# A change to a kernel

A Trainium2 kernel in Tile for eight cores. Each change is traced through the code before it is run; then its result is given, and at the end why.

## The inputs

From the reference program:

~~~python
D_MODEL = 1024
BATCH = 1
SEQ = 256
DEPTH = 2
N_MIXERS = 2
N_POOL_GROUPS = 4
POOL_GROUP = D_MODEL // N_POOL_GROUPS
POOL_WINDOWS = (2, 4, 8, 16)
N_HEADS = 16
QK_NOPE = 64
QK_ROPE = 32
V_HEAD = 64
Q_LORA = D_MODEL // 4
KV_LORA = D_MODEL // 8
ROPE_THETA = 10000.0
D_FF = 11 * D_MODEL // 4
Q_BLOCK = 128
EPS = 1e-6
N_MOD = 9
N_POOL_LAYERS = (DEPTH + 1) // 2
N_MLA_LAYERS = DEPTH // 2
ATTN_SCALE = (QK_NOPE + QK_ROPE) ** -0.5
kernel_name = "hybrid_pool_mla_macaron_encoder"
_drawn_inputs = setup_float32
def setup_float32(seed: int = 0) -> dict:
    key = jax.random.key(0)
    ks = jax.random.split(key, 20)
    n = jax.random.normal
    f32 = jnp.float32
    return {
        "x": n(ks[0], (BATCH, SEQ, D_MODEL), f32),
        "c": n(ks[1], (BATCH, D_MODEL), f32),
        "ada_w": n(ks[2], (DEPTH, D_MODEL, N_MOD * D_MODEL), f32) * (0.5 * D_MODEL ** -0.5),
        "ada_b": n(ks[3], (DEPTH, N_MOD * D_MODEL), f32) * 0.01,
        "norm_g": 1.0 + 0.05 * n(ks[4], (DEPTH, 6, D_MODEL), f32),
        "ffn_w_in": n(ks[5], (DEPTH, 2, D_MODEL, 2 * D_FF), f32) * D_MODEL ** -0.5,
        "ffn_w_out": n(ks[6], (DEPTH, 2, D_FF, D_MODEL), f32) * D_FF ** -0.5,
        "pool_w": n(ks[7], (N_POOL_LAYERS, N_POOL_GROUPS, POOL_GROUP, POOL_GROUP), f32) * POOL_GROUP ** -0.5,
        "pool_b": n(ks[8], (N_POOL_LAYERS, N_POOL_GROUPS, POOL_GROUP), f32) * 0.01,
        "pool_scale": 1.0 + 0.05 * n(ks[9], (N_POOL_LAYERS, D_MODEL), f32),
        "mla_w_in": n(ks[10], (N_MLA_LAYERS, D_MODEL, Q_LORA + KV_LORA + QK_ROPE), f32) * D_MODEL ** -0.5,
        "mla_q_norm": 1.0 + 0.05 * n(ks[11], (N_MLA_LAYERS, Q_LORA), f32),
        "mla_kv_norm": 1.0 + 0.05 * n(ks[12], (N_MLA_LAYERS, KV_LORA), f32),
        "mla_w_uq": n(ks[13], (N_MLA_LAYERS, Q_LORA, N_HEADS, QK_NOPE + QK_ROPE), f32) * Q_LORA ** -0.5,
        "mla_w_uk": n(ks[14], (N_MLA_LAYERS, KV_LORA, N_HEADS, QK_NOPE), f32) * KV_LORA ** -0.5,
        "mla_w_uv": n(ks[15], (N_MLA_LAYERS, KV_LORA, N_HEADS, V_HEAD), f32) * KV_LORA ** -0.5,
        "mla_w_o": n(ks[16], (N_MLA_LAYERS, N_HEADS * V_HEAD, D_MODEL), f32) * (N_HEADS * V_HEAD) ** -0.5,
    }
def setup_float32(seed=0):
    import zlib
    import numpy as np
    out = dict(_drawn_inputs(seed))
    spreads = {}
    factors = {'pool_b': 4.215, 'mla_q_norm': 5.6}
    for name, (base, spread) in spreads.items():
        noise = np.random.default_rng([zlib.crc32(name.encode()), seed]).standard_normal(out[name].shape)
        drawn = base * np.exp(spread * noise) if base else spread * noise
        out[name] = __import__('jax').numpy.asarray(drawn.astype(out[name].dtype))
    for name, factor in factors.items():
        out[name] = (out[name] * factor).astype(out[name].dtype)
    return out
def setup_inputs():
    return {k: jnp.asarray(v).astype(jnp.bfloat16) for k, v in setup_float32(0).items()}
~~~

## The kernel

This version passes the check below. Parts that the changes do not touch are left out, as marked.

~~~python
import math
import numpy as np
from concourse import mybir
import concourse.bass as bass
from concourse.masks import make_identity
ALU = mybir.AluOpType
AF = mybir.ActivationFunctionType
BF = mybir.dt.bfloat16
F32 = mybir.dt.float32
P = 128
NS = 2
TT = 256 // NS
T = TT // 8
HALO = 8
WIN = T + 2 * HALO
NCH = TT + 2 * HALO
NT = NS * T
DFF = 352
FT = ((0, 128), (128, 128), (256, 96))
POOL_WINDOWS = (2, 4, 8, 16)
SCALE = float((64 + 32) ** -0.5)
EPS = 1e-6
SET_LE = "natural_log_exp_and_others"
def input_shard_spec():
    return {"ffn_w_out": (None, None, ("core_a", "core_b", "hbm"), None)}
def _tables():
    inv = 1.0 / (10000.0 ** (np.arange(0, 32, 2, dtype=np.float32) / 32.0))
    ang = np.arange(256, dtype=np.float32)[:, None] * inv[None, :].astype(np.float32)
    cos, sin = np.cos(ang).astype(np.float32), np.sin(ang).astype(np.float32)
    ncol = 2 * NT + NS * 4 * T + NS * WIN
    tab = np.zeros((8, P, ncol), np.float32)
    for r in range(8):
# ... lines 33 to 35 left out
        tab[r, :, 0:NT] = np.tile(np.concatenate([c, c], 0), (4, 1))
        tab[r, :, NT:2 * NT] = np.tile(np.concatenate([-sn, sn], 0), (4, 1))
        o = 2 * NT
        for s in range(NS):
            t = s * TT + r * T + np.arange(T)
            for w in POOL_WINDOWS:
                hi = np.clip(t + w // 2, 0, 256)
                lo = np.clip(t - w // 2, 0, 256)
                tab[r, :, o:o + T] = (1.0 / (hi - lo).astype(np.float32))[None, :]
                o += T
        for s in range(NS):
            t = s * TT + r * T - HALO + np.arange(WIN)
            tab[r, :, o:o + WIN] = ((t >= 0) & (t < 256)).astype(np.float32)[None, :]
            o += WIN
    return tab.reshape(8 * P, ncol)
def bc(ap, dim, n):
    a = ap.unsqueeze(dim)
    shape = list(a.shape)
    shape[dim] = n
    return a.broadcast_to(shape)
PE, ACT, DVE = "PE", "ACT", "DVE"
GAP = {PE: 200, ACT: 150, DVE: 130}
class Thread:
    def __init__(self, gen, ready):
        self.gen, self.ready, self.want, self.done = gen, ready, None, False
class Driver:
    def __init__(self, warm=None):
        self.free = {PE: 0.0, ACT: 0.0, DVE: 0.0}
        self.warm = warm
        self.dma = 0.0
    def run(self, gens):
        threads = [Thread(g, 0.0) for g in gens]
        joins = {}
        def advance(i, th):
            while True:
                try:
                    w = th.gen.send(th.last) if getattr(th, "last", None) is not None else next(th.gen)
                except StopIteration:
                    th.done = True
                    return
                th.last = None
                if isinstance(w, (int, float)):
                    th.ready += w
                elif isinstance(w, tuple) and w[0] == "SEND":
                    self.dma = max(th.ready + 410, self.dma) + w[1]
                    th.ready = self.dma + 380
                elif isinstance(w, tuple) and w[0] == "LOAD":
                    self.dma = max(th.ready + 900, self.dma) + w[1]
                elif isinstance(w, tuple):
                    th.want = w
                    return
                elif isinstance(w, Thread):
                    th.want = w
                    return
                else:
                    t = Thread(w, th.ready)
                    threads.insert(threads.index(th) + 1, t)
                    advance(0, t)
                    th.last = t
        for th in list(threads):
            advance(0, th)
        while True:
            for th in list(threads):
                while not th.done and isinstance(th.want, Thread) and th.want.done:
                    th.ready = max(th.ready, th.want.ready)
                    advance(0, th)
            live = [th for th in threads if not th.done and not isinstance(th.want, Thread)]
            if not live:
                break
            th = min(live, key=lambda q: (max(q.ready, self.free[q.want[0]]) + (q.want[3] if len(q.want) > 3 else 0)))
            e, ns = th.want[0], th.want[1]
            start = max(th.ready, self.free[e])
            if e == PE and self.warm:
                idle = start - self.free[e]
                self.warm(int(max(0.0, idle - 100) * 0.65 / 131))
            self.free[e] = start + ns
            th.ready = start + (ns + GAP[e] if len(th.want) == 2 or th.want[2] else 0)
            advance(0, th)
def kernel(tc, ins, outs):
# ... lines 115 to 118 left out
    NTAB = tab_np.shape[1]
# ... lines 120 to 126 left out
    ):
        py = pg
        mod_r = [cst.tile([P, 8, 3], F32, name=f"modr{i}") for i in range(6)]
        NPC = 2
        CPP = 8 // NPC
        rv, hall = {}, {}
        for f in range(4):
            w = WIN if f == 0 else T
            for s in range(NS):
                for q in range(NPC):
                    rv[f, s, q] = cst.tile([P, 8, CPP, w], BF, name=f"rv{f}{s}{q}")
                if f > 0:
                    hall[f, s] = cst.tile([P, 8, 8, T], BF, name=f"hall{f}{s}")
        h0 = cst.tile([P, 8, 256 + 2 * HALO], BF, name="h0", tag="h0")
        h0v = [h0[:, :, HALO + s * TT:HALO + (s + 1) * TT] for s in range(NS)]
        ckr = cst.tile([P, 2, 8, NT], BF, name="ckr")
        oall = [[nc.dram_tensor(f"oall{i}", [8, T, 512], BF) for i in range(2)], [cst.tile([T, 8, 512], BF, name=f"oall1{i}") for i in range(2)]]
        shared = [t[:] if not isinstance(t, bass.AP) else t for t in [*mod_r, *rv.values(), *hall.values(), *h0v, ckr, *sum(oall, [])]]
        with tc.collective(replica_groups=groups, shared_outs=shared, sems=len(shared)) as cc, tc.manual_schedule():
            sems = iter(cc.sems)
            def gather(out, in_, pat):
                s = next(sems)
                inc = cc.remote_dma_broadcast_einops(out, in_, remote_sem=s, repeat=pat)
                cc.wait_inc(s, inc, acquire=[out])
            def alltoall(out, in_, pat):
                s = next(sems)
                inc = cc.remote_dma_broadcast_einops(out, in_, remote_sem=s, rearrange=pat)
                cc.wait_inc(s, inc, acquire=[out])
            def load(out, in_, gate=None):
                d = nc.sync.dma_start(out=out, in_=in_)
                if gate is not None:
                    tc.add_manual_dep(d.ins, gate.ins.name, mybir.DependencyInfo(mybir.DependencyClass.Sync, mybir.DependencyReason.DATA), reason="pace the loads")
            queue = []
            def later(cost, out, in_):
                queue.append((cost, out, in_))
            plan = {"m1": 4, "m2": 5, "h1": (3, 0), "m3": 4, "f1": (0, 4), "h2": (0, 0), "f2": (4, 0), "m4": 5}
            def pump(n, gate):
                total = 0
                for _ in range(n):
                    ns, out, in_ = queue.pop(0)
                    load(out, in_, gate)
                    gate = None
                    total += ns
                return "LOAD", total
            cin = cst.tile([27, P], BF, name="cin")
            load(cin[0:8, :], ins["c"][0].rearrange("(k p) -> k p", p=P))
            w2_0 = cst.tile([P, 3, 1024], BF, name="w2_0", tag="w2_0")
# ... lines 174 to 176 left out
            x_in = cst.tile([NT, 1024], BF, name="x_in")
            load(x_in[:], xd.rearrange("(s t) f -> s t f", s=NS)[:, bass.ds(pid * T, T), :])
            ada = [cst.tile([P, 8, 384], BF, name=f"ada{i}", tag=f"ada{i % 3}") for i in range(6)]
            def load_ada(i, fn=later):
                l, sub = i // 3, i % 3
                src = ins["ada_w"][l, :, bass.ds(pid * 384 + sub * 3072, 384)].rearrange("(k p) f -> p k f", p=P)
                fn(2383, ada[i][:], src)
            def now(cost, out, in_):
                load(out, in_)
            load_ada(0, now)
            gin = cst.tile([96, P], BF, name="gin")
            load(gin[:], ins["norm_g"].rearrange("l n (k p) -> (l n k) p", p=P))
            bin_ = [cst.tile([72, P], BF, name=f"bin{l}") for l in range(2)]
            for l in range(2):
                load(bin_[l][:], ins["ada_b"][l].rearrange("(k p) -> k p", p=P))
            tab = cst.tile([P, NTAB], F32, name="tab")
            x_halo = cst.tile([NS * 2 * HALO, 1024], BF, name="x_halo")
            def load_small(gate):
                load(tab[:], tab_d[bass.ds(pid * P, P), :], gate)
                near = xd[bass.ds(pid * T + T, HALO), :]
                near = bass.AP(near.tensor, near.offset, [[(TT - HALO - T) * 1024, 2], [1024, HALO], [1, 1024]])
                load(x_halo[0:2 * HALO, :], near)
                load(x_halo[2 * HALO:3 * HALO, :], xd[bass.ds((pid * T + 256 - HALO) % 256, HALO), :])
                load(x_halo[3 * HALO:4 * HALO, :], xd[bass.ds((pid * T + TT + T) % 256, HALO), :])
# ... lines 201 to 204 left out
            w1 = [cst.tile([P, 8, 2, DFF], BF, name=f"w1_{f}", tag=f"w1_{f % 2}") for f in range(4)]
            w2 = [w2_0] + [cst.tile([P, 3, 1024], BF, name=f"w2_{f}", tag=f"w2_{f % 2}") for f in range(1, 4)]
            def load_w1(f, g, fn=later):
                l, i = f // 2, f % 2
                src = ins["ffn_w_in"][l, i, :, bass.ds(pid * DFF + g * 2816, DFF)].rearrange("(k p) f -> p k f", p=P)
                for k in (0, 4):
                    fn(1093, w1[f][:, k:k + 4, g, :], src[:, k:k + 4, :])
            def load_w2(f, fn=later):
                l, i = f // 2, f % 2
                for t, (o, m) in enumerate(FT):
                    if f == 0 and t < 2:
                        continue
                    fn(800, w2[f][0:m, t, :], ins["ffn_w_out"][l, i, o:o + m, :])
            load_w1(0, 0)
            pump(2, None)
            load_w1(0, 1)
            load_w2(0)
            load_ada(1)
            load_ada(2)
            pw = cst.tile([P, 4, 2, 256], BF, name="pw", tag="pw")
# ... lines 225 to 228 left out
            win = cst.tile([P, 8, 416], BF, name="win")
            wuq = cst.tile([P, 2, 16, 96], BF, name="wuq")
            wuk = cst.tile([P, 16, 64], BF, name="wuk")
            wuv = cst.tile([P, 16, 64], BF, name="wuv")
            wo = cst.tile([P, 8, 1024], BF, name="wo")
# ... lines 234 to 250 left out
            ident = cst.tile([P, P], BF, name="ident")
            make_identity(nc, ident[:])
            wz = cst.tile([P, 512], BF, name="wz")
            nc.vector.memset(wz[:], 0.0)
            ones = {}
            for n in (1024, 256, 128):
                ones[n] = cst.tile([P, P], BF, name=f"ones{n}")
                nc.vector.memset(ones[n][:], 1.0 / n)
            eps = cst.tile([P, 1], F32, name="eps")
            nc.vector.memset(eps[:], EPS)
            one = cst.tile([P, 1], F32, name="one")
# ... lines 262 to 265 left out
            def warm(n):
                if n > 0:
                    ps = pwm.tile([P, 256], F32, name="ps_w", tag="w")
                    for _ in range(n):
                        nc.tensor.matmul(ps[:], lhsT=wz[:, 0:P], rhs=wz[:, 0:256], start=True, stop=True)
            prm = cst.tile([P, 268], F32, name="prm")
            C0, G0, B0 = 0, 28, 124
            ps = pt.tile([P, 8], BF, name="ps_c", tag="t")
            nc.tensor.transpose(ps[:], cin[0:8, :], ident[0:8, 0:8])
            cT = cst.tile([P, 8], BF, name="cT")
            cf32 = cst.tile([P, 8], F32, name="cf32")
            nc.scalar.activation(cf32[:], ps[:], AF.Exp, scale=-1.0)
            nc.scalar.activation(cf32[:], cf32[:], AF.Ln, bias=one[:])
            nc.scalar.activation(cf32[:], cf32[:], AF.Exp, scale=-1.0)
            nc.vector.tensor_tensor(out=cT[:], in0=cf32[:], in1=ps[:], op=ALU.mult)
            pool_s = prm[:, 16:24]
            qn_g, kv_g = prm[:, 24:26], prm[:, 26:27]
            def norm_g(l, n):
                return prm[:, G0 + (l * 6 + n) * 8:G0 + (l * 6 + n) * 8 + 8]
            def wait_dma(ns):
                yield "SEND", ns
            def mod_send(i):
                yield PE, 620
                ps = pt.tile([P, 3], F32, name="ps_mod", tag="t")
                for b in range(3):
                    for k in range(8):
                        nc.tensor.matmul(ps[:, b:b + 1], lhsT=ada[i][:, k, b * P:(b + 1) * P], rhs=cT[:, k:k + 1], start=(k == 0), stop=(k == 7))
                yield DVE, 68, True, 400
                loc = cst.tile([P, 3], F32, name=f"modl{i}")
                d = nc.vector.tensor_copy(out=loc[:], in_=ps[:])
                gather(mod_r[i][:], loc[:], "R p f -> S p R f")
                t = yield wait_dma(34)
                return d, t
            def mod_steps(i, use):
                d, t = yield from mod_send(i)
                if f"m{i}" in plan:
                    yield pump(plan[f"m{i}"], d)
                yield t
                yield use
                if i < 5:
                    yield DVE, 450, True, 200
                    mod_use(i)()
            mods = {}
            def mod_use(i, eng=None):
                eng = eng or nc.vector
                l, sub = i // 3, i % 3
                m = cst.tile([P, 24], F32, name=f"mod{i}")
                o = B0 + 72 * l + 24 * sub
                eng.tensor_tensor(out=m[:], in0=mod_r[i][:].rearrange("p r f -> p (r f)"), in1=prm[:, o:o + 24], op=ALU.add)
                a = cst.tile([P, 8], F32 if i else BF, name=f"moda{i}")
                eng.scalar_tensor_tensor(out=a[:], in0=m[:, 8:16], scalar=1.0, in1=norm_g(l, 2 * sub), op0=ALU.add, op1=ALU.mult)
                b = cst.tile([P, 8], BF, name=f"modb{i}")
                eng.tensor_copy(out=b[:], in_=m[:, 0:8])
                cf = cst.tile([P, 8], F32, name=f"modc{i}")
                mods[i] = (a, b, cf)
                def later_part():
                    eng.scalar_tensor_tensor(out=cf[:], in0=m[:, 16:24], scalar=1.0, in1=norm_g(l, 2 * sub + 1), op0=ALU.add, op1=ALU.mult)
                    if sub != 1:
                        eng.tensor_scalar(out=cf[:], in0=cf[:], scalar1=0.5, scalar2=None, op0=ALU.mult)
                return later_part
            MASK0 = 2 * NT + NS * 4 * T
            xw = cst.tile([P, 8, NS, WIN], F32, name="xw")
            xs = [xw[:, :, s, :] for s in range(NS)]
            xo = [xw[:, :, s, HALO:HALO + T] for s in range(NS)]
            ps_x = py.tile([P, 8, NT], BF, name="ps_x", tag="g")
# ... lines 331 to 333 left out
            sqx = cst.tile([P, 8, NT], BF, name="sqx")
            nc.scalar.activation(sqx[:], ps_x[:], AF.Square)
            ps = pt.tile([P, NT], F32, name="ps_x2", tag="t")
            for k in range(8):
                nc.tensor.matmul(ps[:], lhsT=ones[1024][:], rhs=sqx[:, k, :], start=(k == 0), stop=(k == 7))
            rx = cst.tile([P, NT], F32, name="rx")
            nc.scalar.activation(rx[:], ps[:], AF.Ln, bias=eps[:])
            nc.scalar.activation(rx[:], rx[:], AF.Exp, scale=-0.5)
            xr = cst.tile([P, 8, NT], BF, name="xr")
            nc.vector.tensor_tensor(out=xr[:], in0=ps_x[:], in1=bc(rx[:], 1, 8), op=ALU.mult)
            for s in range(NS):
                nc.scalar.copy(xo[s], ps_x[:, :, s * T:(s + 1) * T])
            g0 = mod_send(0)
            while True:
                try:
                    next(g0)
# ... lines 350 to 353 left out
            ps = pg.tile([P, 240], BF, name="ps_prm", tag="g")
# ... lines 355 to 362 left out
            for s in range(NS):
                hb = cst.tile([P, 8, T], BF, name=f"hb0{s}")
                nc.vector.tensor_tensor(out=hb[:], in0=xr[:, :, s * T:(s + 1) * T], in1=bc(ab0[:], 2, T), op=ALU.mult)
                d = nc.vector.tensor_tensor(out=hb[:], in0=hb[:], in1=bc(mods[0][1][:], 2, T), op=ALU.add)
                hbs.append(hb)
            for s, hb in enumerate(hbs):
                gather(h0v[s].rearrange("p c (R t) -> p c R t", R=8), hb[:], "R p c t -> S p c R t")
            pump(1, d)
            load_small(None)
            pump(2, None)
            rest0()
            warm(8)
            def late_setup():
                ps = pt.tile([P, 28], BF, name="ps_prm2", tag="t")
                yield PE, 60
                nc.tensor.transpose(ps[:, 0:27], cin[:], ident[0:27, 0:27])
                yield DVE, 93
                nc.vector.tensor_copy(out=prm[:, 0:27], in_=ps[:, 0:27])
                yield 2000
                yield PE, 300
                ps = pg.tile([P, 8, 4, HALO], BF, name="ps_h", tag="g")
                for j in range(8):
                    nc.tensor.transpose(ps[:, j, :, :].rearrange("p a t -> p (a t)"), x_halo[:, j * P:(j + 1) * P], ident[0:NT, 0:NT])
                for s in range(NS):
                    for a in range(2):
                        yield DVE, 135
                        lo = a * (HALO + T)
                        m = tab[:, MASK0 + s * WIN + lo:MASK0 + s * WIN + lo + HALO]
                        nc.vector.tensor_tensor(out=xw[:, :, s, lo:lo + HALO], in0=ps[:, :, (2, 0, 1, 3)[2 * s + a], :], in1=bc(m, 1, 8), op=ALU.mult)
                nc.gpsimd.tensor_copy(out=rcb[:].rearrange("p s g t -> p (s g t)"), in_=tab[:, 2 * NT:MASK0])
                nc.gpsimd.tensor_copy(out=pbb[:], in_=bc(prm[:, 8:16], 2, T))
                nc.gpsimd.tensor_tensor(out=s2[:], in0=pool_s, in1=pool_s, op=ALU.mult)
                nc.gpsimd.tensor_tensor(out=wones[:], in0=bc(s2[:], 2, P), in1=bc(ones[1024][:], 1, 8), op=ALU.mult)
            rcb = cst.tile([P, NS, 4, T], BF, name="rcb")
            pbb = cst.tile([P, 8, T], BF, name="pbb")
            wones = cst.tile([P, 8, P], BF, name="wones")
            s2 = cst.tile([P, 8], F32, name="s2_")
            def ffn_steps(f, s, pumps=(0, 0)):
                n = NCH if f == 0 else TT
                w = WIN if f == 0 else T
                act = wk.tile([P, 3, n], BF, name="act", tag=f"act{s}")
                order = [(0, 0), (1, 0), (0, 1), (1, 1), (2, 0), (2, 1)] if (f, s) == (0, 0) else [(t, g) for t in range(3) for g in range(2)]
                def silu(m, ps, sg, e):
                    yield ACT, 160
                    nc.scalar.activation(e[0:m, :], ps[0:m, :], AF.Exp, scale=-1.0)
                    yield ACT, 300
                    nc.scalar.activation(e[0:m, :], e[0:m, :], AF.Ln, bias=one[0:m, :])
                    yield ACT, 210
                    nc.scalar.activation(sg[0:m, :], e[0:m, :], AF.Exp, scale=-1.0)
                def keep(m, ps, gs):
                    yield 290
                    yield DVE, 200
                    nc.vector.tensor_copy(out=gs[0:m, :], in_=ps[0:m, :])
                def gated(t, m, ps, sg, th, gs, tg):
                    yield tg
                    yield DVE, 205
                    nc.vector.tensor_tensor(out=gs[0:m, :], in0=ps[0:m, :], in1=gs[0:m, :], op=ALU.mult)
                    yield th
                    yield DVE, 135
                    nc.vector.tensor_tensor(out=act[0:m, t, :], in0=gs[0:m, :], in1=sg[0:m, :], op=ALU.mult)
                def ups(ps, t, o, m, g, k0):
                    for k in range(k0, k0 + 4):
                        rhs = h0[:, k, s * TT:s * TT + NCH] if f == 0 else hall[f, s][:, :, k, :]
                        nc.tensor.matmul(ps[0:m, :], lhsT=w1[f][:, k, g, o:o + m], rhs=rhs, start=(k == 0), stop=(k == 7))
                ths, gates = [], {}
                for t, g in order:
                    o, m = FT[t]
                    for k0 in (0, 4):
                        yield PE, 4 * n * 0.51, False, 150
                        if k0 == 0:
                            ps = pg.tile([P, n], F32, name="ps_g", tag="g")
                        ups(ps, t, o, m, g, k0)
                        yield 4 * n * 0.51
                    if g == 0:
                        sg = wk.tile([P, n], BF, name="sg", tag=f"sg{s}{t % 2}")
                        gs = wk.tile([P, n], BF, name="gs", tag=f"gs{s}{t % 2}")
                        e = wk.tile([P, n], F32, name="e", tag=f"e{s}{t % 2}")
                        th = yield silu(m, ps, sg, e)
                        tg = yield keep(m, ps, gs)
                        gates[t] = (sg, th, gs, tg)
                    else:
                        ths.append((yield gated(t, m, ps, *gates[t])))
                def downs(ps, u, j, ts):
                    for t in ts:
                        m = FT[t][1]
                        nc.tensor.matmul(ps[:, u, :], lhsT=w2[f][0:m, t, j * P:(j + 1) * P], rhs=act[0:m, t, :], start=(t == 0), stop=(t == 2))
                def evac(q, c, nc_, ps, ys, on_act):
                    yield (ACT, 52 + 0.833 * nc_ * 8 * w) if on_act else (DVE, 67 + 133 * nc_ * w // 16)
                    src = ps[:]
                    if f == 0:
                        src = bass.AP(src.tensor, src.offset, [list(src.ap[0]), [n, nc_], [T, 8], [1, w]])
                    else:
                        src = src.rearrange("p c (s t) -> p c s t", t=T)
                    dst = ys[:, :, c:c + nc_, :].rearrange("p s c t -> p c s t")
                    last[q] = nc.scalar.copy(dst, src) if on_act else nc.vector.tensor_copy(out=dst, in_=src)
                last = {}
                def send(q, ys, ths):
                    for th in ths:
                        yield th
                    alltoall(rv[f, s, q][:], ys[:], "R p S c t -> S p R c t")
                    t = yield wait_dma(364 if w == T else 728)
                    if pumps[q]:
                        yield pump(pumps[q], last[q])
                    yield t
                snd = []
                for q in range(NPC):
                    ys = wk.tile([P, 8, CPP, w], BF, name="ys", tag=f"ys{s}{q}")
                    ev, first = [], {}
                    if q == 0:
                        yield ths[0]
                        yield ths[1]
                        for c, nc_ in ((0, 2), (2, 1)):
                            yield PE, 2 * n * 0.51
                            first[c] = pg.tile([P, nc_, n], F32, name="ps_y", tag="g")
                            downs(first[c], 0, c, (0, 1))
                        yield ths[2]
                    for c, nc_, on_act in ((0, 2, q == 1), (2, 1, True), (3, 1, False)):
                        ns = (3 * nc_ - 2 * (c in first)) * n * 0.51
                        yield PE, ns, False
                        ps = first.get(c) or pg.tile([P, nc_, n], F32, name="ps_y", tag="g")
                        for u in range(nc_):
                            downs(ps, u, q * CPP + c + u, (2,) if u == 0 and c in first else (0, 1, 2))
                        yield ns
                        ev.append((yield evac(q, c, nc_, ps, ys, on_act)))
                    snd.append((yield send(q, ys, ev)))
                return snd
            def mean_sq(sq, w, tag, lhs=None):
                yield PE, 230
                ps = pt.tile([P, w], F32, name="ps_q", tag="t")
                for k in range(8):
                    nc.tensor.matmul(ps[:], lhsT=lhs[:, k, :] if lhs is not None else ones[1024][:], rhs=sq[:, k, :], start=(k == 0), stop=(k == 7))
                yield ACT, 170
                l = wk.tile([P, w], F32, name="ls", tag=f"ls{tag}")
                nc.scalar.activation(l[:], ps[:], AF.Ln, bias=eps[:])
                yield ACT, 120
                r = wk.tile([P, w], BF, name="rs", tag=f"rs{tag}")
                nc.scalar.activation(r[:], l[:], AF.Exp, scale=-0.5)
                return r
            def ysum(f, s, snd):
                w = WIN if f == 0 else T
                ps = None
                for q in range(NPC):
                    yield snd[q]
                    yield PE, 8 * max(26, CPP * w * 0.51)
                    if ps is None:
                        ps = pt.tile([P, 8, w], F32, name="ps_s", tag="t")
                    for r in range(8):
                        nc.tensor.matmul(ps[:, q * CPP:(q + 1) * CPP, :], lhsT=ident[:], rhs=rv[f, s, q][:, r, :, :], start=(r == 0), stop=(r == 7))
                return ps[:]
            def dve(w, half):
                return 67 + 8 * w / (1.92 if half else 0.96)
            def residual(i, s, y, x, w, out=None, cf=None, lhs=None):
                cf = cf or mods[i][2]
                yield ACT, 52 + 6.67 * w, False
                sq = wk.tile([P, 8, w], BF, name="sq", tag=f"sqy{s}{w}")
                nc.scalar.activation(sq[:], y, AF.Square)
                yield DVE, dve(w, False), False
                t = wk.tile([P, 8, w], BF, name="t1", tag=f"t1{s}{w}")
                nc.vector.tensor_tensor(out=t[:], in0=y, in1=bc(cf[:], 2, w), op=ALU.mult)
                yield 52 + 6.67 * w + 150
                r = yield from mean_sq(sq, w, f"y{s}{w}", lhs)
                yield DVE, dve(w, True)
                nc.vector.tensor_tensor(out=t[:], in0=t[:], in1=bc(r[:], 1, 8), op=ALU.mult)
                yield DVE, dve(w, False)
                nc.vector.tensor_tensor(out=x if out is None else out, in0=x, in1=t[:], op=ALU.add)
            def prenorm(i, s, x, w, out, bm=None):
                a, b, _ = mods[i]
                yield ACT, 94 + 6.67 * w, False
                sq = wk.tile([P, 8, w], BF, name="sq", tag=f"sqx{s}{w}")
                nc.scalar.activation(sq[:], x, AF.Square)
                yield DVE, dve(w, False), False
                t = wk.tile([P, 8, w], BF, name="t2", tag=f"t2{s}{w}")
                nc.vector.tensor_tensor(out=t[:], in0=x, in1=bc(a[:], 2, w), op=ALU.mult)
                yield 94 + 6.67 * w + 150
                r = yield from mean_sq(sq, w, f"x{s}{w}")
                yield DVE, dve(w, True)
                nc.vector.tensor_tensor(out=t[:], in0=t[:], in1=bc(r[:], 1, 8), op=ALU.mult)
                yield DVE, dve(w, True)
                return nc.vector.tensor_tensor(out=out, in0=t[:], in1=bc(b[:], 2, w) if bm is None else bm, op=ALU.add)
            def send_h(i, f, s, n):
                hb = wk.tile([P, 8, T], BF, name="hb", tag=f"hb{s}")
                d = yield from prenorm(i, s, xo[s], T, hb[:])
                gather(hall[f, s][:], hb[:], "R p c t -> S p R c t")
                t = yield wait_dma(728)
                if n:
                    yield pump(n, d)
                yield t
            def pool(s, h):
                H = HALO
                tot = wk.tile([P, 8, T], BF, name="tot", tag=f"tot{s}")
                def add(out, a, b):
                    nc.vector.tensor_tensor(out=out, in0=a, in1=b, op=ALU.add)
                yield DVE, 170
                s1 = wk.tile([P, 6, WIN], BF, name="s1", tag=f"s1{s}")
# ... lines 557 to 559 left out
                s2 = wk.tile([P, 4, WIN], BF, name="s2", tag=f"s2{s}")
# ... lines 561 to 563 left out
                s3 = wk.tile([P, 2, WIN], BF, name="s3", tag=f"s3{s}")
# ... lines 565 to 568 left out
                yield DVE, 135
                nc.vector.tensor_tensor(out=tot[:].rearrange("p (g k) t -> p g k t", k=2), in0=tot[:].rearrange("p (g k) t -> p g k t", k=2), in1=bc(rcb[:, s, :, :], 2, 2), op=ALU.mult)
                yield DVE, 135
                nc.vector.tensor_tensor(out=tot[:], in0=tot[:], in1=h[:, :, H:H + T], op=ALU.subtract)
                yield PE, 16 * 27 + 60
                ps = py.tile([P, 8, T], F32, name="ps_p", tag="g")
                nc.tensor.matmul(ps[:].rearrange("p c t -> p (c t)"), lhsT=ident[:], rhs=pbb[:].rearrange("p c t -> p (c t)"), start=True, stop=False)
                for g in range(4):
                    for do in range(2):
                        j = 2 * g + do
                        for k in range(2):
                            nc.tensor.matmul(ps[:, j, :], lhsT=pw[:, g, k, do * P:(do + 1) * P], rhs=tot[:, 2 * g + k, :], start=False, stop=(k == 1 and j == 7))
                return ps[:]
            hm = cst.tile([P, 8, NT], BF, name="hm")
            cfp = cst.tile([P, 8], F32, name="cfp")
            bms = {}
            setup = {}
            def setup_done(i):
                while i not in setup:
                    yield ACT, 0, True, 300
                yield setup[i]
            krw = cst.tile([P, 8, 2, 4, 32], BF, name="krw")
            bd = cst.tile([P, 4, 4, NT], BF, name="bd")
            nc.gpsimd.memset(bd[:], 0.0)
            wukT = cst.tile([P, 8, P], BF, name="wukT")
            late = {}
            def prep_k():
                nc.gpsimd.tensor_copy(out=krw[:, :, 0, :, :], in_=bc(win[:, :, 384:416], 2, 4))
                nc.gpsimd.tensor_copy(out=krw[:, :, 1, :, 0:16], in_=bc(win[:, :, 400:416], 2, 4))
                nc.gpsimd.tensor_copy(out=krw[:, :, 1, :, 16:32], in_=bc(win[:, :, 384:400], 2, 4))
            def prep_q():
                wqn = late["wqn"] = cst.tile([P, 2, 16, 64], BF, name="wqn", tag="h0")
                wqr = late["wqr"] = cst.tile([P, 2, 2, 2, 8, 32], BF, name="wqr", tag="pw")
                nc.gpsimd.tensor_copy(out=wqn[:], in_=wuq[:, :, :, 0:64])
                for k in range(2):
                    for v, parts in enumerate((((0, 32, 64),), ((0, 16, 80), (16, 32, 64)))):
                        for lo, hi, o in parts:
                            nc.gpsimd.tensor_copy(out=wqr[:, k, v, :, :, lo:hi].rearrange("p b a r -> p a b r"), in_=wuq[:, k, :, o:o + hi - lo].rearrange("p (a b) r -> p a b r", b=2))
            def prep_pool():
                yield 3000
                yield DVE, 0, True, 0
                prep_k()
                yield 5500
                yield DVE, 0, True, 0
                prep_q()
            def prep_uk():
                for a in (0, 4):
                    yield PE, 230
                    ps = pg.tile([P, 4, P], BF, name="ps_wuk", tag="g")
                    for j in range(4):
                        nc.tensor.transpose(ps[:, j, :], wuk[:, 2 * (a + j):2 * (a + j) + 2, :].rearrange("p h n -> p (h n)"), ident[:])
                    yield (DVE, 600, False) if a == 0 else (ACT, 478)
                    if a == 0:
                        nc.vector.tensor_copy(out=wukT[:, a:a + 4, :], in_=ps[:])
                    else:
                        nc.scalar.copy(wukT[:, a:a + 4, :], ps[:])
            def stream0(s):
                if s == 1:
                    yield 1500
                    setup[0] = yield late_setup()
                snd = yield from ffn_steps(0, s)
                setup[1 + s] = yield mod_steps(1 + s, (0, 800)[s])
                y = yield from ysum(0, s, snd)
                yield from setup_done(0)
                yield from residual(0, s, y, xs[s], WIN)
                yield from setup_done(1)
                if s == 0:
                    nc.gpsimd.tensor_tensor(out=cfp[:], in0=mods[1][2][:], in1=pool_s, op=ALU.mult)
                    for u in range(NS):
                        bms[u] = cst.tile([P, 8, WIN], BF, name=f"bm{u}")
                        nc.gpsimd.tensor_tensor(out=bms[u][:], in0=bc(mods[1][1][:], 2, WIN), in1=bc(tab[:, MASK0 + u * WIN:MASK0 + (u + 1) * WIN], 1, 8), op=ALU.mult)
                h = wk.tile([P, 8, WIN], BF, name="hp", tag=f"hp{s}")
                yield from prenorm(1, s, xs[s], WIN, h[:], bm=bms[s][:])
                y = yield from pool(s, h)
                yield from residual(1, s, y, xo[s], T, cf=cfp, lhs=wones)
                yield from setup_done(2)
                yield from send_h(2, 1, s, plan["h1"][s])
                snd = yield from ffn_steps(1, s, (0, plan["f1"][s]))
                if s == 0:
                    setup[3] = yield mod_steps(3, 800)
                y = yield from ysum(1, s, snd)
                yield from residual(2, s, y, xo[s], T)
                yield from setup_done(3)
                yield from send_h(3, 2, s, plan["h2"][s])
                if s == 1:
                    yield prep_pool()
                snd = yield from ffn_steps(2, s, (0, plan["f2"][s]))
                if s == 1:
                    yield prep_uk()
                    setup[4] = yield mod_steps(4, 800)
                y = yield from ysum(2, s, snd)
                yield from residual(3, s, y, xo[s], T)
                yield from setup_done(4)
                yield from prenorm(4, s, xo[s], T, hm[:, :, s * T:(s + 1) * T])
            drv = Driver(warm)
            drv.run([stream0(s) for s in range(NS)])
            cosT, sinT = tab[:, 0:NT], tab[:, NT:2 * NT]
            lsc = cst.tile([P, 1], F32, name="lsc")
            nc.gpsimd.memset(lsc[:], math.log(SCALE))
            ql = cst.tile([P, 16, NT], BF, name="ql")
            ckk = cst.tile([P, 2, P], BF, name="ckk")
            pay = cst.tile([P, 2, NT], BF, name="pay")
            ol = cst.tile([P, 16, NT], BF, name="ol")
            ob = cst.tile([P, 8, NT], BF, name="ob")
            box = {}
            def attn_kv(ps_c, ps_k):
                yield 200
                yield ACT, 80, False
                sq = wk.tile([P, NT], BF, name="sq", tag="sqkv")
                nc.scalar.activation(sq[:], ps_c[:], AF.Square)
                k1 = wk.tile([P, 2, NT], F32, name="k1")
                yield DVE, 102, False
                nc.vector.tensor_tensor(out=k1[:, 0, :], in0=ps_k[:, 0, :], in1=cosT, op=ALU.mult)
                yield DVE, 102, False
                nc.vector.tensor_tensor(out=k1[:, 1, :], in0=ps_k[:, 1, :], in1=sinT, op=ALU.mult)
                yield 220
                yield PE, 30
                ps = pt.tile([P, NT], F32, name="ps_q", tag="t")
                nc.tensor.matmul(ps[:], lhsT=ones[128][:], rhs=sq[:], start=True, stop=True)
                yield DVE, 102, False
                nc.vector.tensor_tensor(out=pay[:, 1, :], in0=k1[:, 0, :], in1=k1[:, 1, :], op=ALU.add)
                yield ACT, 171
                r = wk.tile([P, NT], F32, name="rs", tag="rskv")
# ... lines 692 to 694 left out
                yield DVE, 163
                d = nc.vector.scalar_tensor_tensor(out=pay[:, 0, :], in0=ps_c[:], scalar=kv_g, in1=r[:], op0=ALU.mult, op1=ALU.mult)
                gather(ckr[:], pay[:], "R p c t -> S p c R t")
                t = yield wait_dma(364)
                yield pump(len(queue), d)
                yield t
                yield PE, 110
                ps = pt.tile([P, 2, P], BF, name="ps_ck", tag="t")
                for kt in range(2):
                    nc.tensor.transpose(ps[:, kt, :], ckr[:, 0, 4 * kt:4 * kt + 4, :].rearrange("p a b -> p (a b)"), ident[:])
                yield ACT, 264, False
                nc.scalar.copy(ckk[:], ps[:])
            def attn_rq(ps_q):
                yield 200
                yield ACT, 105
                sq = wk.tile([P, 2, NT], BF, name="sq", tag="sqq")
                nc.scalar.activation(sq[:], ps_q[:], AF.Square)
                yield PE, 55
                ps = pt.tile([P, NT], F32, name="ps_q", tag="t")
                for k in range(2):
                    nc.tensor.matmul(ps[:], lhsT=ones[256][:], rhs=sq[:, k, :], start=(k == 0), stop=(k == 1))
                yield ACT, 171
                r = box["rq"] = wk.tile([P, NT], F32, name="rs", tag="rsq")
# ... lines 718 to 720 left out
                cs = box["cs"] = wk.tile([P, 2, NT], F32, name="cs")
                yield DVE, 200
                nc.vector.tensor_tensor(out=cs[:], in0=tab[:, 0:2 * NT].rearrange("p (a t) -> p a t", a=2), in1=bc(r[:], 1, 2), op=ALU.mult)
            def attn_rope(ps_qr):
                q1 = wk.tile([P, 2, 4, NT], BF, name="q1")
                for v in range(2):
                    yield DVE, 202
                    nc.vector.tensor_tensor(out=q1[:, v, :, :], in0=ps_qr[:, v, :, :], in1=bc(box["cs"][:, v, :], 1, 4), op=ALU.mult)
                for j in range(4):
                    sl = slice(32 * j, 32 * j + 32)
                    if j < 2:
                        yield DVE, 135, False
                    (nc.vector if j < 2 else nc.gpsimd).tensor_tensor(out=bd[sl, :, j, :], in0=q1[sl, 0, :, :], in1=q1[sl, 1, :, :], op=ALU.add)
                yield 270
            def attn_group(g, kv):
                yield PE, 220
                ps = pg.tile([P, 256], F32, name="ps_sc", tag="g")
                nc.tensor.matmul(ps[:], lhsT=ql[:, 4 * g:4 * g + 4, :].rearrange("p a b -> p (a b)"), rhs=ckr[:, 0, :, :], start=True, stop=False)
                nc.tensor.matmul(ps[:], lhsT=bd[:, g, :, :].rearrange("p a b -> p (a b)"), rhs=ckr[:, 1, :, :], start=False, stop=True)
                nmx = wk.tile([P, 1], F32, name="nmx", tag=f"nmx{g}")
                yield DVE, 331
                nc.vector.tensor_reduce(out=nmx[:], in_=ps[:], axis=mybir.AxisListType.X, op=ALU.max, negate=True)
                yield ACT, 450
                pn = wk.tile([P, 256], BF, name="pn", tag=f"pn{g}")
                sm = wk.tile([P, 1], F32, name="sm", tag=f"sm{g}")
# ... lines 746 to 749 left out
                dg = wk.tile([P, P], BF, name="dg", tag=f"dg{g}")
                nc.vector.tensor_scalar(out=dg[:], in0=ident[:], scalar1=sm[:], scalar2=None, op0=ALU.mult)
                yield PE, 115
                pst = py.tile([P, 2, P], F32, name="ps_pt", tag="g")
                for kt in range(2):
                    nc.tensor.matmul(pst[:, kt, :], lhsT=pn[:, kt * P:(kt + 1) * P], rhs=dg[:], start=True, stop=True)
                pT = wk.tile([P, 2, P], BF, name="pT", tag=f"pT{g}")
                yield ACT, 264
# ... lines 758 to 760 left out
                pso = pt.tile([P, 4, NT], F32, name="ps_ol", tag="t")
# ... lines 762 to 767 left out
                if f"pso{h}" not in box:
                    box[f"pso{h}"] = pg.tile([P, 4, NT], F32, name="ps_o", tag="g")
# ... lines 770 to 772 left out
            def mod5_use():
                yield DVE, 450, True, 0
                mod_use(5)()
            def attention():
                yield PE, 16 * 30, False
                ps_q = pg.tile([P, 2, NT], F32, name="ps_lq", tag="g")
# ... lines 779 to 782 left out
                def attn_cq():
                    yield 200
                    yield DVE, 135
                    nc.vector.tensor_tensor(out=cq[:], in0=ps_q[:], in1=bc(qn_g, 2, NT), op=ALU.mult)
                cq = wk.tile([P, 2, NT], BF, name="cq")
# ... lines 788 to 790 left out
                ps_c = pg.tile([P, NT], F32, name="ps_c", tag="g")
                ps_k = pg.tile([P, 2, NT], F32, name="ps_k", tag="g")
# ... lines 793 to 800 left out
                ps_qn = py.tile([P, 8, NT], F32, name="ps_qn", tag="g")
# ... lines 802 to 805 left out
                ps_qr = pg.tile([P, 2, 4, NT], F32, name="ps_qr", tag="g")
# ... lines 807 to 812 left out
                qn = wk.tile([P, 8, NT], BF, name="qn")
                nc.vector.tensor_tensor(out=qn[:], in0=ps_qn[:], in1=bc(box["rq"][:], 1, 8), op=ALU.mult)
                rope = yield attn_rope(ps_qr)
                for par in range(2):
                    yield PE, 8 * 27, False
                    ps_ql = (py, pg)[par].tile([P, 8, NT], F32, name="ps_ql", tag="g")
# ... lines 819 to 830 left out
                ps_ym = box["ym"] = py.tile([P, 8, NT], F32, name="ps_ym", tag="g")
# ... lines 832 to 847 left out
            def stream1(s):
# ... lines 849 to 853 left out
                xb = wk.tile([P, 8, T], BF, name="xb", tag=f"xb{s}")
# ... lines 855 to 861 left out
                for i in range(2):
                    yield PE, 200, False
                    ps = (py, pt)[i].tile([T, 4, P], BF, name="ps_out", tag="gt"[i])
# ... lines 865 to 867 left out
                    ot = wk.tile([T, 512], BF, name="ot", tag=f"ot{s}{i}")
# ... lines 869 to 879 left out
~~~

## The check

Each version is built for the chip and then run in the instruction-level simulator with its race detector on. The run must end, and the outputs must be finite and agree with the reference within bounds. A version can fail by a data race, a semaphore race, a deadlock, NaN or inf, wrong values, a read of memory that it has not written, or a refusal by the build. The simulator fills memory that was never written with NaN and refuses most reads of bytes that still belong to an earlier tile. Tile gives a tile its slot at its first write; tiles of one tag take their slots in the order in which the code first writes them, while other ready work may be reordered; a deadlock over slots is found when the kernel is built.

## Change 1, to the kernel above

~~~diff
--- before.py
+++ after.py
@@ -63,6 +63,7 @@
         self.free = {PE: 0.0, ACT: 0.0, DVE: 0.0}
         self.warm = warm
         self.dma = 0.0
+        self.live = 0
     def run(self, gens):
         threads = [Thread(g, 0.0) for g in gens]
         joins = {}
@@ -102,8 +103,11 @@
             live = [th for th in threads if not th.done and not isinstance(th.want, Thread)]
             if not live:
                 break
+            live = [th for th in live if len(th.want) < 5 or self.live + th.want[4] <= 5] or live
             th = min(live, key=lambda q: (max(q.ready, self.free[q.want[0]]) + (q.want[3] if len(q.want) > 3 else 0)))
             e, ns = th.want[0], th.want[1]
+            if len(th.want) > 4:
+                self.live += th.want[4]
             start = max(th.ready, self.free[e])
             if e == PE and self.warm:
                 idle = start - self.free[e]
@@ -379,7 +383,7 @@
                 yield DVE, 93
                 nc.vector.tensor_copy(out=prm[:, 0:27], in_=ps[:, 0:27])
                 yield 2000
-                yield PE, 300
+                yield PE, 300, True, 0, 1
                 ps = pg.tile([P, 8, 4, HALO], BF, name="ps_h", tag="g")
                 for j in range(8):
                     nc.tensor.transpose(ps[:, j, :, :].rearrange("p a t -> p (a t)"), x_halo[:, j * P:(j + 1) * P], ident[0:NT, 0:NT])
@@ -389,6 +393,7 @@
                         lo = a * (HALO + T)
                         m = tab[:, MASK0 + s * WIN + lo:MASK0 + s * WIN + lo + HALO]
                         nc.vector.tensor_tensor(out=xw[:, :, s, lo:lo + HALO], in0=ps[:, :, (2, 0, 1, 3)[2 * s + a], :], in1=bc(m, 1, 8), op=ALU.mult)
+                drv.live -= 1
                 nc.gpsimd.tensor_copy(out=rcb[:].rearrange("p s g t -> p (s g t)"), in_=tab[:, 2 * NT:MASK0])
                 nc.gpsimd.tensor_copy(out=pbb[:], in_=bc(prm[:, 8:16], 2, T))
                 nc.gpsimd.tensor_tensor(out=s2[:], in0=pool_s, in1=pool_s, op=ALU.mult)
@@ -401,25 +406,24 @@
                 n = NCH if f == 0 else TT
                 w = WIN if f == 0 else T
                 act = wk.tile([P, 3, n], BF, name="act", tag=f"act{s}")
-                order = [(0, 0), (1, 0), (0, 1), (1, 1), (2, 0), (2, 1)] if (f, s) == (0, 0) else [(t, g) for t in range(3) for g in range(2)]
-                def silu(m, ps, sg, e):
+                order = [(0, 0), (1, 0), (0, 1), (2, 0), (1, 1), (2, 1)] if (f, s) == (0, 0) else [(0, 0), (0, 1), (1, 0), (2, 0), (1, 1), (2, 1)]
+                def silu(t, m, ps, p):
+                    sg = wk.tile([P, n], BF, name="sg", tag=f"sg{s}{t % 2}")
+                    e = wk.tile([P, n], F32, name="e", tag=f"e{s}{t % 2}")
                     yield ACT, 160
                     nc.scalar.activation(e[0:m, :], ps[0:m, :], AF.Exp, scale=-1.0)
                     yield ACT, 300
                     nc.scalar.activation(e[0:m, :], e[0:m, :], AF.Ln, bias=one[0:m, :])
                     yield ACT, 210
                     nc.scalar.activation(sg[0:m, :], e[0:m, :], AF.Exp, scale=-1.0)
-                def keep(m, ps, gs):
-                    yield 290
-                    yield DVE, 200
-                    nc.vector.tensor_copy(out=gs[0:m, :], in_=ps[0:m, :])
-                def gated(t, m, ps, sg, th, gs, tg):
-                    yield tg
-                    yield DVE, 205
-                    nc.vector.tensor_tensor(out=gs[0:m, :], in0=ps[0:m, :], in1=gs[0:m, :], op=ALU.mult)
+                    yield DVE, 215
+                    nc.vector.tensor_tensor(out=p[0:m, :], in0=ps[0:m, :], in1=sg[0:m, :], op=ALU.mult)
+                    drv.live -= 1
+                def gated(t, m, ps, p, th):
                     yield th
-                    yield DVE, 135
-                    nc.vector.tensor_tensor(out=act[0:m, t, :], in0=gs[0:m, :], in1=sg[0:m, :], op=ALU.mult)
+                    yield DVE, 215
+                    nc.vector.tensor_tensor(out=act[0:m, t, :], in0=ps[0:m, :], in1=p[0:m, :], op=ALU.mult)
+                    drv.live -= 1
                 def ups(ps, t, o, m, g, k0):
                     for k in range(k0, k0 + 4):
                         rhs = h0[:, k, s * TT:s * TT + NCH] if f == 0 else hall[f, s][:, :, k, :]
@@ -428,18 +432,14 @@
                 for t, g in order:
                     o, m = FT[t]
                     for k0 in (0, 4):
-                        yield PE, 4 * n * 0.51, False, 150
+                        yield PE, 4 * n * 0.51, False, 150, int(k0 == 0)
                         if k0 == 0:
                             ps = pg.tile([P, n], F32, name="ps_g", tag="g")
                         ups(ps, t, o, m, g, k0)
                         yield 4 * n * 0.51
                     if g == 0:
-                        sg = wk.tile([P, n], BF, name="sg", tag=f"sg{s}{t % 2}")
-                        gs = wk.tile([P, n], BF, name="gs", tag=f"gs{s}{t % 2}")
-                        e = wk.tile([P, n], F32, name="e", tag=f"e{s}{t % 2}")
-                        th = yield silu(m, ps, sg, e)
-                        tg = yield keep(m, ps, gs)
-                        gates[t] = (sg, th, gs, tg)
+                        p = wk.tile([P, n], BF, name="gs", tag=f"gs{s}{t}")
+                        gates[t] = (p, (yield silu(t, m, ps, p)))
                     else:
                         ths.append((yield gated(t, m, ps, *gates[t])))
                 def downs(ps, u, j, ts):
@@ -448,6 +448,7 @@
                         nc.tensor.matmul(ps[:, u, :], lhsT=w2[f][0:m, t, j * P:(j + 1) * P], rhs=act[0:m, t, :], start=(t == 0), stop=(t == 2))
                 def evac(q, c, nc_, ps, ys, on_act):
                     yield (ACT, 52 + 0.833 * nc_ * 8 * w) if on_act else (DVE, 67 + 133 * nc_ * w // 16)
+                    drv.live -= 1
                     src = ps[:]
                     if f == 0:
                         src = bass.AP(src.tensor, src.offset, [list(src.ap[0]), [n, nc_], [T, 8], [1, w]])
@@ -471,14 +472,14 @@
                     if q == 0:
                         yield ths[0]
                         yield ths[1]
-                        for c, nc_ in ((0, 2), (2, 1)):
-                            yield PE, 2 * n * 0.51
+                        for c, nc_ in ((0, 2), (2, 1), (3, 1)):
+                            yield PE, 2 * n * 0.51, False, 0, 1
                             first[c] = pg.tile([P, nc_, n], F32, name="ps_y", tag="g")
                             downs(first[c], 0, c, (0, 1))
                         yield ths[2]
                     for c, nc_, on_act in ((0, 2, q == 1), (2, 1, True), (3, 1, False)):
                         ns = (3 * nc_ - 2 * (c in first)) * n * 0.51
-                        yield PE, ns, False
+                        yield PE, ns, False, 0, int(c not in first)
                         ps = first.get(c) or pg.tile([P, nc_, n], F32, name="ps_y", tag="g")
                         for u in range(nc_):
                             downs(ps, u, q * CPP + c + u, (2,) if u == 0 and c in first else (0, 1, 2))
@@ -519,6 +520,8 @@
                 yield DVE, dve(w, False), False
                 t = wk.tile([P, 8, w], BF, name="t1", tag=f"t1{s}{w}")
                 nc.vector.tensor_tensor(out=t[:], in0=y, in1=bc(cf[:], 2, w), op=ALU.mult)
+                if lhs is not None:
+                    drv.live -= 1
                 yield 52 + 6.67 * w + 150
                 r = yield from mean_sq(sq, w, f"y{s}{w}", lhs)
                 yield DVE, dve(w, True)
@@ -570,7 +573,7 @@
                 nc.vector.tensor_tensor(out=tot[:].rearrange("p (g k) t -> p g k t", k=2), in0=tot[:].rearrange("p (g k) t -> p g k t", k=2), in1=bc(rcb[:, s, :, :], 2, 2), op=ALU.mult)
                 yield DVE, 135
                 nc.vector.tensor_tensor(out=tot[:], in0=tot[:], in1=h[:, :, H:H + T], op=ALU.subtract)
-                yield PE, 16 * 27 + 60
+                yield PE, 16 * 27 + 60, True, 0, 1
                 ps = py.tile([P, 8, T], F32, name="ps_p", tag="g")
                 nc.tensor.matmul(ps[:].rearrange("p c t -> p (c t)"), lhsT=ident[:], rhs=pbb[:].rearrange("p c t -> p (c t)"), start=True, stop=False)
                 for g in range(4):
@@ -613,7 +616,7 @@
                 prep_q()
             def prep_uk():
                 for a in (0, 4):
-                    yield PE, 230
+                    yield PE, 230, True, 0, 1
                     ps = pg.tile([P, 4, P], BF, name="ps_wuk", tag="g")
                     for j in range(4):
                         nc.tensor.transpose(ps[:, j, :], wuk[:, 2 * (a + j):2 * (a + j) + 2, :].rearrange("p h n -> p (h n)"), ident[:])
@@ -622,6 +625,7 @@
                         nc.vector.tensor_copy(out=wukT[:, a:a + 4, :], in_=ps[:])
                     else:
                         nc.scalar.copy(wukT[:, a:a + 4, :], ps[:])
+                    drv.live -= 1
             def stream0(s):
                 if s == 1:
                     yield 1500
~~~

### Trace

1. Hunks in diff order.
 - `Driver.__init__`: new counter `live`.
 - `Driver.run`: filters requests whose fifth field would lift `self.live` above 5, falling back with `or live`; the chosen request adds its field.
 - `late_setup`: `ps_h` (pool `pg`, tag "g") takes one, returned after the four DVE reads.
 - `ffn_steps`: new `order`; `silu` now allocates `sg` and `e` and ends with a DVE product into `p`; `keep` is gone; `gated` multiplies PSUM by `p`. Tag `gs{s}{t%2}` becomes `gs{s}{t}`. `ps_g` takes one at `k0 == 0`.
 - `evac`: returns one.
 - `q == 0`: a third early tile `(3, 1)`; the `ps_y` requests carry a field.
 - `residual`: returns one if `lhs is not None`. `pool`: `ps_p` takes one. `prep_uk`: takes and returns one per trip.

2. Driver mechanics. A five-field tuple such as `(PE, 300, True, 0, 1)` reaches `th.want = w`, since its first item is neither "SEND" nor "LOAD". `q.want[3]` is still the bias and `th.want[2]` still the gap flag. `self.live` and the local list `live` are different names. `drv.live -= 1` sets an attribute on a closed-over name, and `drv = Driver(warm)` runs before any of these generators advances. `gates[t] = (p, (yield silu(t, m, ps, p)))` receives the Thread through `th.last`, as `th = yield silu(...)` did. `gated(t, m, ps, *gates[t])` gives `p, th`, which matches the new signature.

3. Do takes and returns balance? One `ffn_steps` takes 6 for `ps_g`, 3 in the early loop, 0 for `q = 0` in the second loop (0, 2 and 3 are all in `first`), and 3 for `q = 1`: 12. It returns 3 in `silu`, 3 in `gated` and 6 in `evac`: 12. `ps_h` is 1 and 1, `prep_uk` 2 and 2. `ps_p` is returned only by the residual with `lhs=wones`, which directly follows `pool` in `stream0`. The counter returns to zero after the first run.

4. Is each return placed after the tile's last reader? `silu` reads `ps` in the Exp and in the DVE product, then decrements. `gated` has one reader, before the decrement. `evac` decrements after its yield and emits the copy with no yield between, so no other thread can be granted in that gap. For `ps_p`, the Square on ACT and the product with `cf` on DVE both precede `drv.live -= 1`; later lines use `t`, `r` and `x`. `prep_uk` decrements after the copy. So the count equals counted tiles with a reader still to be emitted.

5. Can every runnable thread be refused, so that `or live` grants a sixth? At `live` = 5 the zero-field requests still pass, since 5 + 0 <= 5. A half-filled `ps_g` is finished by its `k0 = 4` request, field 0. A full g = 0 tile needs only ACT and DVE yields of `silu`; a g = 1 tile needs `th`, then DVE. Early `ps_y` tiles wait on `ths[2]`, whose up-projections are already emitted by that stream. Worst case is both streams in the early loop: 2 + 2 held, one more grant makes 3 + 2, the stream with three goes on through `ths[2]` to its field-0 downs and `evac` returns them. `ps_h`, `ps_p` and the `prep_uk` tiles ask for no second slot before returning. The fallback is not reached in `stream0`.

6. Does a cap of 5 match the slots? The pool lines are left out. The kernel takes `ps_q`, `ps_c`, `ps_k`, `ps_qn` and `ps_qr` from "g" in `attention`, and there are also `pt` and `pwm` against the eight banks the Trainium skill gives under "PSUM — Partial Sum Buffer". Five is consistent, not proven. If it holds, at every grant at least one slot has all its readers already emitted, so the waits follow emission order and cannot form a cycle.

7. SBUF tags `e{s}{t%2}` and `sg{s}{t%2}` are shared by t = 0 and t = 2. Could `silu(2)` write `e` before `silu(0)` has emitted its last use? New children are inserted ahead of older ones, so a tie on a busy ACT favours `silu(2)`. For f > 0, n = 128 and one tile is 8 * 128 * 0.51 = 522 ns; between the ends of (0,0) and (2,0) lie three tiles, 1567 ns. `silu(0)` has its last ACT operation granted at about 160 + 150 + 300 + 150 = 760 ns. The margin is about 800 ns, against other ACT pieces of roughly 265 ns; for (0, 0), n = 144 and the gap is 1763 ns. The other stream's PE use widens it. A crossing would need several long ACT delays in a row, which the loads here do not supply.
 For `sg`, the t = 0 reader is a DVE product that depends on an ACT instruction already queued, so a late emission delays the t = 2 write rather than closing a loop.

8. `p` has one tag per t, so t = 2 does not need the slot that t = 0 holds until `gated(0)`. For t = 2 only 96 rows are written, and `p[0:m]` and `act[0:m, 2]` are read for the same 96. No unwritten row is used. The growth is two 288-byte tags times the buffer count; no total can be formed from the printed code.

9. Operands: both new products are `tensor_tensor` on DVE with one PSUM fp32 input and one bf16 SBUF input, output bf16 in SBUF. The PSUM page allows at most one PSUM tensor input, which holds. Each PSUM tile here starts at partition 0, as does its partner.

10. Values. Before: bf16(bf16(u * bf16(g)) * sg). Now: bf16(u * bf16(g * sg)). The product is the same, with one rounding fewer. `gates[t]` is set before (t,1) in both orders: (0,0),(1,0),(0,1),(2,0),(1,1),(2,1) and (0,0),(0,1),(1,0),(2,0),(1,1),(2,1). `ths` stays t = 0, 1, 2, so the early downs after `ths[0]`, `ths[1]` read written `act` slices.

11. Accumulation bits. The tile for (0, 2) opens u = 0 early and closes it with t = 2; only then does u = 1 issue `start=True`, which clears the bank. At that time u = 0 is complete. The tile for c = 3 holds one group. Matmuls emitted between go to other tiles and so other banks, and PE matmuls complete in program order by "TensorE: Matmul & The Clock Gate". No partial sum is lost.

12. Removed `keep`: its only consumer was the old `gated` via `tg`, which is gone with it; ordering of g = 1 now hangs on `th`, which completes after `p` is written.

13. Second run: `attention`, `stream1` and the later driver call are partly left out. Attention tiles are uncounted. If the same `drv` runs them, ffn 3 balances as in step 3. The printed `ps_out` request has no field and may be made while `live` is 5, but then the other stream alone holds the counted tiles. Of its own, at most three early `ps_y` tiles, or one half-filled `ps_g`, need later PE work; the rest free through ACT and DVE, so a slot can come free.

14. Weighing: the riskiest access is the third early `ps_y` allocation while both streams hold "g" tiles; it is closed by the filter `self.live + th.want[4] <= 5`, with field-0 downs able to drain it. Remaining doubt is a deadlock, if the slot count is below five, a different driver object is used later, or `e` reuse crosses. The forecast is that the version passes.

Verdict before the run: it passes the check (chance of passing: 77 in 100).

### Result

The version passed the check.

## Why change 1 passed

A near version deadlocked:

~~~text
concourse.bass_interp.DeadlockException: Deadlock detected!
Tile e_372 (needed by I-373, InstActivation from kernel.py::414) is waiting for a slot of tag 'e0' of pool 'wk' (bufs=1); all of that tag's slots are held by e_358.
Tile ps_g_415 (needed by I-416, InstMatmult from kernel.py::430) is waiting for a slot of tag 'g' of pool 'pg' (bufs=5); all of that tag's slots are held by ps_g_347, ps_g_360, ps_g_374, ps_g_388, ps_g_404.
If the tiles on a line above must be live at the same time, raise bufs= for their tag or give some of them another tag.
[cut]
~~~

From that version to this one:

~~~diff
--- before.py
+++ after.py
@@ -408,7 +408,7 @@
                 act = wk.tile([P, 3, n], BF, name="act", tag=f"act{s}")
                 order = [(0, 0), (1, 0), (0, 1), (2, 0), (1, 1), (2, 1)] if (f, s) == (0, 0) else [(0, 0), (0, 1), (1, 0), (2, 0), (1, 1), (2, 1)]
-                def silu(m, ps, p):
-                    sg = wk.tile([P, n], BF, name="sg", tag=f"sg{s}")
-                    e = wk.tile([P, n], F32, name="e", tag=f"e{s}")
+                def silu(t, m, ps, p):
+                    sg = wk.tile([P, n], BF, name="sg", tag=f"sg{s}{t % 2}")
+                    e = wk.tile([P, n], F32, name="e", tag=f"e{s}{t % 2}")
                     yield ACT, 160
                     nc.scalar.activation(e[0:m, :], ps[0:m, :], AF.Exp, scale=-1.0)
@@ -440,5 +440,5 @@
                     if g == 0:
                         p = wk.tile([P, n], BF, name="gs", tag=f"gs{s}{t}")
-                        gates[t] = (p, (yield silu(m, ps, p)))
+                        gates[t] = (p, (yield silu(t, m, ps, p)))
                     else:
                         ths.append((yield gated(t, m, ps, *gates[t])))
~~~

What broke in the near version was the scratch tile `e`, not the cap on the PSUM slots. `silu` is a separate thread, and at a new `g == 0` tile the stream spawns another one. For `(f, s) == (0, 0)` the order starts `(0, 0), (1, 0)`. One up-projection takes 8 * 144 * 0.51 = 588 ns, while the first `silu` only asks for its last ACT step about 760 ns after its start (160 + 150 + 300 + 150). So the second `silu` can emit its first Exp before the first has emitted its last read of `e`.

With one tag, `tag=f"e{s}"`, and `bufs=1`, that Exp needs the slot that a later ACT instruction must free, and under `tc.manual_schedule()` ScalarE issues its instructions in the order in which the code emits them. The message shows the first line of this: `e_372` waits for tag `e0`, held by `e_358`. That these are t = 0 and t = 1 is likely. The full `g` tag is likely a consequence, since the tiles' readers sit behind the stuck ACT work.

`tag=f"e{s}{t % 2}"` separates t = 0 and 1, also t = 1 and 2. Only t = 0 and 2 share, three tiles apart. The message's `bufs=5` for `pg` equals the driver's cap of 5.

On a chip. No chip run of this version is shown, and a pass in the simulator leaves that open.

The trace in hindsight. The forecast was right. Step 7 decided it, with step 6. Step 7 asked whether a later `silu` could write `e` before an earlier one's last use, but it took the parity tag as given and did not say that one tag would cross at 588 ns against 760 ns.

False in step 7: "other ACT pieces of roughly 265 ns". An `f == 0` two-chunk `evac` on ACT is 52 + 0.833 * 2 * 8 * 32 = 478 ns, `prep_uk` has 478, and `prenorm` at width 32 has 307. Its margins, 1567 - 760 = 807 and 1763 - 760 = 1003, stand. Step 7's reason for `sg` was too strong as well: a DVE instruction emitted ahead of the t = 0 product and waiting on ACT work behind the t = 2 write would close a loop, and the pass shows only that none did.

The message settles the doubt of step 6: five slots. The pass settles that `e` does not cross for t = 0 and 2; of the fallback it shows only that, if it was ever taken, no deadlock followed. Step 13 rested on left-out lines; step 7's claim about loads was an estimate.

To carry over. When a change moves scratch tiles into concurrently driven generator threads, compare the spacing between spawns with the time to emit the earlier tile's last read, and check that tiles which can overlap have different tags or enough `bufs`.
